# Per-batch split of the output stores, recount of the store semaphores, and placement of the closing wait

A Trainium2 kernel in Tile, reviewed for correctness before it was run.

## The reference

~~~python
import numpy as np
def setup_inputs():
    batch, heads, seq_q, seq_k = 16, 8, 256, 256
    return {
        "x": np.random.randn(batch, heads, seq_q, seq_k).astype(np.float32),
        "lengths": np.random.randint(seq_k // 2, seq_k, size=batch).astype(np.int32),
    }
def reference(x: np.ndarray, lengths: np.ndarray) -> np.ndarray:
    batch, heads, seq_q, seq_k = x.shape
    result = np.zeros_like(x)
    for b in range(batch):
        length = lengths[b]
        masked = x[b, :, :, :length].copy()
        masked = masked - np.max(masked, axis=-1, keepdims=True)
        exp_masked = np.exp(masked)
        result[b, :, :, :length] = exp_masked / np.sum(exp_masked, axis=-1, keepdims=True)
    return result.astype(np.float32)
import numpy as _np_drawn
_drawn = setup_inputs
def setup_inputs():
    _np_drawn.random.seed(256373062)
    return _drawn()
~~~

## The kernel before

This version passed the check below.

~~~python
from contextlib import ExitStack
import concourse.bass as bass
import concourse.tile as tile
from concourse import bass_utils, mybir
from concourse._compat import with_exitstack
F32 = mybir.dt.float32
BF16 = mybir.dt.bfloat16
I32 = mybir.dt.int32
ALU = mybir.AluOpType
EXP = mybir.ActivationFunctionType.Exp
SP = mybir.EngineType.SP
DVE = mybir.EngineType.DVE
ACT = mybir.EngineType.Activation
POOL = mybir.EngineType.Pool
@with_exitstack
def kernel_body(
    ctx: ExitStack,
    tc: tile.TileContext,
    x: bass.AP,
    lengths: bass.AP,
    out: bass.AP,
):
    nc = tc.nc
    P = nc.NUM_PARTITIONS
    batch, heads, seq_q, seq_k = x.shape
    rows = heads * seq_q
    assert rows % P == 0
    nt = rows // P
    half = nt // 2
    x_f = x.rearrange("b h q k -> b (h q) k").rearrange("b (p t) k -> b p t k", p=P)
    out_f = out.rearrange("b h q k -> b (h q) k").rearrange("b (p t) k -> b p t k", p=P)
    slots = min(12, batch)
    ahead = min(4, batch)
    widths = list(range(160, 248, 8))
    low = widths[0]
    parts = [slice(0, half), slice(half, half + half // 2), slice(half + half // 2, nt)]
    mid = seq_k // 2
    pool = ctx.enter_context(tc.tile_pool(name="all", bufs=1))
    psum = ctx.enter_context(tc.tile_pool(name="psum", bufs=1, space=bass.MemoryType.PSUM))
    xt = pool.tile([P, slots, nt, seq_k], F32, name="xt")
    word64 = pool.tile([1, batch], mybir.dt.int64, name="word64")
    word = word64.bitcast(I32)
    word64_p = pool.tile([1, batch], mybir.dt.int64, name="word64_p")
    word_p = word64_p.bitcast(I32)
    len_b = pool.tile([1, batch], BF16, name="len_b")
    ones = pool.tile([1, P], BF16, name="ones")
    len_f = psum.tile([P, batch], F32, name="len_f")
    len_s = pool.tile([P, batch], F32, name="len_s")
    iota_i = pool.tile([P, seq_k], I32, name="iota_i")
    iota_h = pool.tile([P, seq_k], F32, name="iota_h")
    cap = pool.tile([P, 4, seq_k], F32, name="cap")
    row_sum = pool.tile([P, batch, nt], F32, name="row_sum")
    inv_sum = pool.tile([P, batch, nt], F32, name="inv_sum")
    warm = pool.tile([P, 1], F32, name="warm")
    with tc.tile_critical(no_gpsimd_drain=True):
        sem = lambda n: ctx.enter_context(nc.semaphore(n))
        s_word = sem("s_word")
        s_word_p = sem("s_word_p")
        s_ones = sem("s_ones")
        s_lenb = sem("s_lenb")
        s_lenf = sem("s_lenf")
        s_ld = [sem(f"s_ld{b}") for b in range(batch)]
        early = batch - slots
        s_st = [sem(f"s_st{b}") for b in range(early)] + [sem("s_st")] * slots
        s_iota = sem("s_iota")
        s_fill = sem("s_fill")
        s_v = sem("s_v")
        s_min = sem("s_min")
        s_exp = sem("s_exp")
        s_out = sem("s_out")
        def length(engine, b):
            return nc.values_load(
                (word_p if engine == POOL else word)[0:1, 2 * b : 2 * b + 1],
                engines=[engine],
                skip_runtime_bounds_check_because="compared with constants, never an address",
            )
        def load(engine, b, w):
            engine.dma_start(
                out=xt[:, b % slots, :, :w], in_=x_f[b, :, :, :w]
            ).then_inc(s_ld[b], 16)
        load(nc.sync, 0, seq_k)
        nc.scalar.dma_start(out=word64, in_=lengths[None, :]).then_inc(s_word, 16)
        for b in range(1, ahead):
            load(nc.sync, b, seq_k)
        for b in range(batch):
            for k, s in enumerate(parts):
                if k < 2:
                    nc.sync.wait_ge(s_out, 2 * b + k + 1)
                nc.sync.dma_start(
                    out=out_f[b, :, s, :], in_=xt[:, b % slots, s, :]
                ).then_inc(s_st[b], 16)
        nc.sync.wait_ge(s_st[-1], 16 * len(parts) * slots)
        def pick(v, b, ws):
            if len(ws) == 1:
                load(nc.gpsimd, b, ws[0])
                return
            m = (len(ws) - 1) // 2
            with nc.gpsimd.If(v <= ws[m]):
                pick(v, b, ws[: m + 1])
            with nc.gpsimd.Else():
                pick(v, b, ws[m + 1 :])
        nc.gpsimd.dma_start(out=word64_p, in_=lengths[None, :]).then_inc(s_word_p, 16)
        nc.gpsimd.iota(
            iota_i, pattern=[[1, seq_k]], base=0, channel_multiplier=0
        ).then_inc(s_iota, 1)
        nc.gpsimd.memset(ones, 1.0).then_inc(s_ones, 1)
        nc.gpsimd.wait_ge(s_v, 1)
        for b in range(ahead, slots):
            nc.gpsimd.memset(xt[:, b, :, low:], 0.0).then_inc(s_fill, 1)
        nc.gpsimd.wait_ge(s_word_p, 16)
        nc.gpsimd.wait_ge(s_ld[ahead - 2], 16)
        for n in range(ahead, batch):
            if n < slots:
                nc.gpsimd.wait_ge(s_fill, n - ahead + 1)
            else:
                nc.gpsimd.wait_ge(s_st[n - slots], 16 * len(parts))
            pick(length(POOL, n), n, widths + [seq_k])
        nc.tensor.wait_ge(s_ones, 1)
        nc.tensor.wait_ge(s_lenb, 1)
        nc.tensor.matmul(len_f, lhsT=ones, rhs=len_b, start=True, stop=True).then_inc(s_lenf, 1)
        v = 0
        def step(ins):
            nonlocal v
            v += 1
            ins.then_inc(s_v, 1)
        nc.vector.wait_ge(s_iota, 1)
        step(nc.vector.tensor_scalar(out=iota_h, in0=iota_i, scalar1=0.5, scalar2=None, op0=ALU.add))
        nc.vector.wait_ge(s_word, 16)
        nc.vector.tensor_copy(out=len_b, in_=word[:, ::2]).then_inc(s_lenb, 1)
        nc.vector.wait_ge(s_lenf, 1)
        step(nc.vector.tensor_copy(out=len_s, in_=len_f))
        nc.vector.wait_ge(s_v, v)
        def make_cap(b):
            step(
                nc.vector.tensor_scalar(
                    out=cap[:, b % 4, :],
                    in0=iota_h,
                    scalar1=len_s[:, b : b + 1],
                    scalar2=-1.0e30,
                    op0=ALU.subtract,
                    op1=ALU.mult,
                )
            )
            return v
        cap_at = {b: make_cap(b) for b in range(2)}
        def clip(b, lo, hi):
            t = xt[:, b % slots]
            return nc.vector.tensor_tensor(
                out=t[:, :, lo:hi],
                in0=t[:, :, lo:hi],
                in1=cap[:, b % 4, None, lo:hi].to_broadcast([P, nt, hi - lo]),
                op=ALU.min,
            )
        def mask(b):
            if b + 1 < batch and b + 1 not in cap_at:
                cap_at[b + 1] = make_cap(b + 1)
            v_len = length(DVE, b)
            nc.vector.wait_ge(s_v, cap_at[b])
            nc.vector.wait_ge(s_ld[b], 16)
            with nc.vector.If(v_len < mid):
                clip(b, 0, mid)
            clip(b, mid, seq_k).then_inc(s_min, 1)
        mask(0)
        for b in range(batch):
            if b + 1 < batch:
                mask(b + 1)
            t = xt[:, b % slots]
            for h in range(2):
                s = slice(h * half, (h + 1) * half)
                nc.vector.wait_ge(s_exp, 2 * b + h + 1)
                step(nc.vector.reciprocal(out=inv_sum[:, b, s], in_=row_sum[:, b, s]))
                nc.vector.wait_ge(s_v, v)
                ins = nc.vector.tensor_tensor(
                    out=t[:, s, :],
                    in0=t[:, s, :],
                    in1=inv_sum[:, b, s, None].to_broadcast([P, half, seq_k]),
                    op=ALU.mult,
                )
                ins.then_inc(s_out, 1)
        nc.scalar.activation(out=warm, in_=nc.const_aps.tensor(0.0, (P, 1), F32), func=EXP)
        for first, last in ((0, slots), (slots, batch)):
            with nc.Fori(first, last, 1, engines=[ACT]) as i:
                nc.scalar.wait_ge(s_min, i + 1)
                slot = i - first
                for j in range(nt):
                    e = xt[:, bass.ds(slot, 1), j, :]
                    ins = nc.scalar.activation(
                        out=e,
                        in_=e,
                        func=EXP,
                        accum_out=row_sum[:, bass.ds(i, 1), j],
                    )
                    if (j + 1) % half == 0:
                        ins.then_inc(s_exp, 1)
_INS = ['x', 'lengths']
_OUTS = [((16, 8, 256, 256), 'float32')]
def kernel(**inputs):
    import numpy as _np
    import concourse.bacc as _bacc
    import concourse.tile as _tile
    from concourse import mybir as _mybir
    from concourse.bass_utils import run_bass_kernel_spmd as _run
    nc = _bacc.Bacc("TRN2", target_bir_lowering=False, num_devices=1)
    arrays, args = {}, []
    for name in _INS:
        a = _np.ascontiguousarray(inputs[name])
        if a.dtype.kind in "iu":
            a = a.astype(_np.int64)
        arrays[f"in_{name}_dram"] = a
        args.append(nc.dram_tensor(f"in_{name}_dram", a.shape, _mybir.dt.from_np(a.dtype), kind="ExternalInput").ap())
    for i, (shape, dtype) in enumerate(_OUTS):
        dt = _mybir.dt.from_np(_np.dtype(dtype))
        args.append(nc.dram_tensor(f"out_{i}_dram", shape, dt, kind="ExternalOutput").ap())
    with _tile.TileContext(nc) as tc:
        kernel_body(tc, *args)
    r = _run(nc, [arrays], core_ids=[0])
    got = tuple(r.results[0][f"out_{i}_dram"] for i in range(len(_OUTS)))
    return got[0]
~~~

## The change

The change sizes the output stores by their place in the run. Early batches keep a half and two quarters, batches 10, 11 and 15 go out as two halves, and batches 12 to 14 as one whole-tile store each. Fewer, larger transfers near the end should cut fixed cost. The wait for the last stores moves behind the critical section, so that the section's closing work can overlap the transfers still in flight.

~~~diff
--- before.py
+++ after.py
@@ -32,9 +32,18 @@
     slots = min(12, batch)
     ahead = min(4, batch)
     widths = list(range(160, 248, 8))
     low = widths[0]
-    parts = [slice(0, half), slice(half, half + half // 2), slice(half + half // 2, nt)]
+    quarter = nt // 4
+    cuts = lambda b: (
+        [0, half, half + quarter, nt]
+        if b < slots - 2
+        else [0, half, nt]
+        if b < slots or b == batch - 1
+        else [0, nt]
+    )
+    def parts(b):
+        return [slice(i, j) for i, j in zip(cuts(b), cuts(b)[1:])]
     mid = seq_k // 2
     pool = ctx.enter_context(tc.tile_pool(name="all", bufs=1))
     psum = ctx.enter_context(tc.tile_pool(name="psum", bufs=1, space=bass.MemoryType.PSUM))
     xt = pool.tile([P, slots, nt, seq_k], F32, name="xt")
@@ -51,10 +60,10 @@
     cap = pool.tile([P, 4, seq_k], F32, name="cap")
     row_sum = pool.tile([P, batch, nt], F32, name="row_sum")
     inv_sum = pool.tile([P, batch, nt], F32, name="inv_sum")
     warm = pool.tile([P, 1], F32, name="warm")
+    sem = lambda n: ctx.enter_context(nc.semaphore(n))
     with tc.tile_critical(no_gpsimd_drain=True):
-        sem = lambda n: ctx.enter_context(nc.semaphore(n))
         s_word = sem("s_word")
         s_word_p = sem("s_word_p")
         s_ones = sem("s_ones")
         s_lenb = sem("s_lenb")
@@ -82,15 +91,13 @@
         nc.scalar.dma_start(out=word64, in_=lengths[None, :]).then_inc(s_word, 16)
         for b in range(1, ahead):
             load(nc.sync, b, seq_k)
         for b in range(batch):
-            for k, s in enumerate(parts):
-                if k < 2:
-                    nc.sync.wait_ge(s_out, 2 * b + k + 1)
+            for s in parts(b):
+                nc.sync.wait_ge(s_out, 2 * b + (s.stop - 1) // half + 1)
                 nc.sync.dma_start(
                     out=out_f[b, :, s, :], in_=xt[:, b % slots, s, :]
                 ).then_inc(s_st[b], 16)
-        nc.sync.wait_ge(s_st[-1], 16 * len(parts) * slots)
         def pick(v, b, ws):
             if len(ws) == 1:
                 load(nc.gpsimd, b, ws[0])
                 return
@@ -112,9 +119,9 @@
         for n in range(ahead, batch):
             if n < slots:
                 nc.gpsimd.wait_ge(s_fill, n - ahead + 1)
             else:
-                nc.gpsimd.wait_ge(s_st[n - slots], 16 * len(parts))
+                nc.gpsimd.wait_ge(s_st[n - slots], 16 * len(parts(n - slots)))
             pick(length(POOL, n), n, widths + [seq_k])
         nc.tensor.wait_ge(s_ones, 1)
         nc.tensor.wait_ge(s_lenb, 1)
         nc.tensor.matmul(len_f, lhsT=ones, rhs=len_b, start=True, stop=True).then_inc(s_lenf, 1)
@@ -191,8 +198,9 @@
                         accum_out=row_sum[:, bass.ds(i, 1), j],
                     )
                     if (j + 1) % half == 0:
                         ins.then_inc(s_exp, 1)
+    nc.sync.wait_ge(s_st[-1], 16 * sum(len(parts(b)) for b in range(early, batch)))
 _INS = ['x', 'lengths']
 _OUTS = [((16, 8, 256, 256), 'float32')]
 def kernel(**inputs):
     import numpy as _np
~~~

## The check

The check is the build for the chip, then a run in the instruction-level simulator with its race detector on. The run must end, and the outputs must be finite and agree with the reference within bounds. The ways it can end:

A. it passes
B. a data race: two accesses to the same memory (SBUF, PSUM or DRAM) that nothing orders, a PSUM bank conflict among them
C. a semaphore race: a wait that different increments can meet, or an increment or clear that is not ordered with a wait and can change what the wait sees
D. deadlock or hang: instructions wait on each other for ever, whether the build finds the cycle, the simulator stops, or the run times out
E. NaN or inf turns up in an output or on the way
F. wrong values: finite, but they differ from the reference by more than the check allows
G. a read of memory that was never written or still holds another tile's data, or an access out of bounds
H. the build refuses the kernel: no space, an operand or instruction that the hardware rules do not allow, or a check of the builder such as low-precision accumulation
I. the chip stops the program with an error

## The review, before the run

**Store splits.** With `nt = 16`, `half = 8`, `quarter = 4`, `slots = 12` and `batch = 16`, `cuts(b)` gives these lists:
- b = 0..9: [0, 8, 12, 16], three stores.
- b = 10, 11, 15: [0, 8, 16], two stores.
- b = 12, 13, 14: [0, 16], one store.

Each list covers 0..16 once, so every output row is written exactly once.

**Stores against the multiplies.** The wait is `2 * b + (s.stop - 1) // half + 1`. A stop of 8 gives 2b+1, and stops of 12 and 16 give 2b+2. The vector engine raises `s_out` once per half, in batch order. A whole-tile store therefore waits for both halves. The third store of an early batch now repeats its predecessor's wait, which is harmless.

**Slot reuse.** Loads 12..15 overwrite slots 0..3 after `s_st[n - slots]` reaches `16 * len(parts(n - slots))`, which is 48. Batches 0..3 each have their own semaphore and three stores of 16. The wait therefore equals the full total, and no partial completion of another DMA can meet it. The coarser stores start at batch 10 and gate no load.

**Shared store semaphore.** Batches 4..15 share `s_st[-1]`. Batches 4..9 give 18 stores, 10 and 11 give 4, 12..14 give 3, and 15 gives 2. That is 27 stores, or 432. The final wait sums the same function over `range(early, batch)` with `early = 4`, so it also asks for 432. It is the only wait on this semaphore and asks for every increment. This avoids the hazard of partial completions that the Trainium skill's page "DMA: Bandwidth & Descriptors" describes for DMAs sharing a semaphore.

**Progress.** `mask(12)` runs in vector iteration 11. Load 12 needs only the stores of batch 0, hence `s_out` at 2. Load 15 needs batch 3, hence `s_out` at 8, long before `mask(15)` in iteration 14. No cycle appears inside the section.

**Shapes.** A whole-tile store is [128, 16, 256] fp32, the same form as the opening `load(nc.sync, b, seq_k)`. Its outer dimension is still 128 partitions, and its descriptor count is small.

**Names and lifetimes.** Every `len(parts)` became a call. `early` and `s_st` are still in scope after the `with`. Moving the `sem` lambda changes nothing: each semaphore still enters the function's `ctx`, which closes after the last line. The freed numbers are therefore not returned before the final wait is traced.

**Unchanged.** The Pool fills, the width tree, the cap ring of 4, the clip, the exp loop, the row sums and the lone PSUM matmul are as before. Numerics and initialised bytes are the same.

**Least trusted place.** `nc.sync.wait_ge(s_st[-1], ...)` now stands outside `tc.tile_critical`. It names no tile, so no access history ties it to the section. If it were placed ahead of the section on the sync engine, that engine would wait for 432 from stores it has yet to issue, a certain hang.

Against that, the section is an atomic unit, comes first in program order, and has no producer before it. It is ready at once with the better priority, and the wait should follow it in the sync engine's stream.

A second risk is a semaphore clear at the end that is not ordered with the remaining increments. The closing drain and all-engine barrier come after the sync engine's wait, so a clear behind that barrier is ordered.

A third risk is that the builder rejects a manual wait outside a critical section, or drops it. Nothing in the kernel excludes this. No later code touches `xt` or `out`, so stores still in flight when the section ends meet no conflicting access.

Chances: A 68%, B 3%, C 8%, D 12%, E 1%, F 2%, G 1%, H 4%, I 1%.

Forecast: A

## The result

The version deadlocked.

~~~text
DeadlockException: Deadlock detected!
  line 222, in kernel: with _tile.TileContext(nc) as tc:
~~~

## The repair

A later version passed the same check. Against the failing version:

~~~diff
--- before.py
+++ after.py
@@ -97,6 +97,7 @@
                 nc.sync.dma_start(
                     out=out_f[b, :, s, :], in_=xt[:, b % slots, s, :]
                 ).then_inc(s_st[b], 16)
+        nc.sync.wait_ge(s_st[-1], 16 * sum(len(parts(b)) for b in range(early, batch)))
         def pick(v, b, ws):
             if len(ws) == 1:
                 load(nc.gpsimd, b, ws[0])
@@ -199,7 +200,6 @@
                     )
                     if (j + 1) % half == 0:
                         ins.then_inc(s_exp, 1)
-    nc.sync.wait_ge(s_st[-1], 16 * sum(len(parts(b)) for b in range(early, batch)))
 _INS = ['x', 'lengths']
 _OUTS = [((16, 8, 256, 256), 'float32')]
 def kernel(**inputs):
~~~

## Which parts matter

Each of these was run through the same check:

- only the part of the repair at lines 100 to 100 (from `def pick(v, b, ws):`) of the failing version: deadlocked, as before
- only the part of the repair at lines 202 to 202 (from `nc.sync.wait_ge(s_st[-1], 16 * sum(len(parts(b)) for b in range(early,`) of the failing version: failed with a semaphore race ("SemaphoreRace: The program ends on core 0 but no engine of the core is ordered after these semaphore increments. Wait for each on core 0 before the program ends (a plain Pool drain also waits for Pool's own DMAs): /   semaphore $125 s_st: SP (I-106) (incremented it to 16), SP (I-108) (incremented it to 32), SP (I-110) (incremented it to 48), 23 more, and last SP (I-158) (incremented it to 432)")

## Why

The fault is the placement of the last line of `kernel_body`, `nc.sync.wait_ge(s_st[-1], 16 * sum(len(parts(b)) for b in range(early, batch)))`. It stands outside `with tc.tile_critical(no_gpsimd_drain=True):`. Every increment it needs is made inside that section.

The count itself is right. Batches 4 to 9 issue 18 stores, batches 10 and 11 issue 4, batches 12 to 14 issue 3, and batch 15 issues 2. That is 27 stores of 16, or 432. The semaphore-race message of the partial run confirms it: it lists three stores, 23 more and a last one that reaches 432.

In code order the holder comes first. The sync engine issues the stores with `.then_inc(s_st[b], 16)` inside the section, and the waiter is the final line, after the section. Executed in that order, the wait would be met once the stores landed.

The exception is raised at `with _tile.TileContext(nc) as tc:`. Tile schedules on leaving that context, so this is a build-time finding and the run in the simulator had not begun. Outside the section the wait is a separate item for the scheduler. It names no tile, so no access history ties it to the stores. Apart from the sync engine that they share, its only link to them in the code is a hand-made semaphore.

One order fits the message. If the wait goes ahead of the section on the sync engine, that engine waits for 432 and never reaches its own stores, which alone raise the count.

The run with only the added inner wait supports a placement fault. There the section itself already waits for the same 432, so an outer wait reached afterwards would be met at once. It still deadlocked. Two readings fit: the scheduler did not take the outer wait after the section, or its deadlock check did not credit the increments made inside. The message prints no order and no instruction, so the evidence does not settle which.

Two edits make up the repair, and the part runs show that both are needed:

- Deleting the outer wait removes the deadlock. With only that edit the build passes this point, and the check fails instead with a semaphore race, because no engine is ordered after the 27 increments when the program ends.
- Adding the same wait inside the section, behind the store loop, answers that second failure. By itself it leaves the deadlock.

Together they move the wait. This is a cure: the wait now follows the stores in the sync engine's own stream inside the section and asks for the full total. The deletion alone would have swapped one fault for another.

The rest of the change does not cause the deadlock by itself, though the moved wait was not run without it. The repaired version keeps `cuts`, `parts(b)`, the wait `2 * b + (s.stop - 1) // half + 1`, the slot-reuse wait `16 * len(parts(n - slots))` and the moved `sem` lambda, and it passes.

## On a chip

The build stops here, so no program reaches a chip. If the wait were emitted ahead of the sync engine's stores, the code shows that the engine could never issue what it waits for; the Trainium skill's page "Debugging Trainium Hangs" names unsatisfiable semaphore waits as a cause of hangs. That this order would have been emitted is not shown.

## The review in hindsight

The review named the place and a mechanism that fits under "Least trusted place", down to "a certain hang", yet forecast A and gave D 12%.

The step that carried the forecast without support is "It is ready at once with the better priority, and the wait should follow it in the sync engine's stream." It treats readiness and code position as an ordering. As far as the code shows, the wait also has no producer that Tile can see through a tile. The priority was assumed, and so was the scheduler's ability to satisfy a hand-made semaphore across the section's edge.

The code showed the contrast before any run: every other `wait_ge` stands inside the section, the version that passed kept its last store wait there too, and the moved line names no tile. The review had itself written "no access history ties it to the section". With nothing to close that suspicion, D deserved far more than 12%.

The total of 432, the slot-reuse waits and the finding of no cycle inside the section were right.

## What to carry to other kernels

When a change moves a manual semaphore wait across the edge of a Tile critical section, ask what the scheduler can see that ties it to its increments. If it names no tile, code order alone is no evidence that it will be satisfied; here the build found a deadlock even when an equal wait stood inside the section. Keep such a wait in the section, behind the instructions of its own engine that raise the semaphore. Do not simply drop it either: without it the check reported store increments that no engine was ordered after at the program's end.
